# A change to a kernel

A Trainium2 kernel in raw Bass. Each change is traced through the code before it is run; then its result is given, and at the end why.

## The inputs

From the reference program:

~~~python
D_MODEL = 1024
BATCH = 1
SEQ = 256
DEPTH = 2
GRID_W = 64
D_MIX = D_MODEL
GROUP_W = D_MIX // 4
HEAD_DIM = 64
CONV_A_WIDTH = 31
GQA_HEADS = GROUP_W // HEAD_DIM
GQA_KV_HEADS = 2
CHUNK = 128
SGU_GROUPS = GROUP_W // HEAD_DIM
SGU_GROUP_DIM = GROUP_W // SGU_GROUPS
MLA_HEADS = GROUP_W // HEAD_DIM
MLA_Q_LORA = 3 * D_MODEL // 16
MLA_KV_LORA = D_MODEL // 8
MLA_NOPE = 64
MLA_ROPE = 32
MLA_V = GROUP_W // MLA_HEADS
Q_BLOCK = 128
ROPE_THETA = 10000.0
D_FF = 2816
FFN_CONV_WIDTH = 3
DEEPNORM_ALPHA = (2 * DEPTH) ** 0.25
DEEPNORM_BETA = (8 * DEPTH) ** -0.25
LN_EPS = 1e-5
RMS_EPS = 1e-6
SPLIT_SIZES = (2 * GROUP_W,
               GQA_HEADS * HEAD_DIM,
               GQA_KV_HEADS * HEAD_DIM,
               GQA_KV_HEADS * HEAD_DIM,
               2 * GROUP_W,
               MLA_Q_LORA,
               MLA_KV_LORA,
               MLA_ROPE)
D_IN_PROJ = sum(SPLIT_SIZES)
FFN_RESIDUAL = 0.5
SSD_HEADS = 16
SSD_HEAD_DIM = 64
SSD_GROUPS = 2
BLOCK = 128
def setup_inputs(seed=0):
    out = dict(first_inputs(seed))
    for name, value in second_inputs(seed + 1).items():
        if name != "x":
            out[name + "_2"] = value
    return out
def setup_inputs(seed=0):
    import zlib
    import numpy as np
    out = dict(_drawn_inputs(seed))
    spreads = {}
    factors = {'conv_a_b': 6.826,
     'ln_a_g': 8.0,
     'ln_a_b': 8.0,
     'qk_norm_q': 8.0,
     'qk_norm_k': 8.0,
     'sgu_ln_g': 8.0,
     'sgu_ln_b': 8.0,
     'sgu_b': 8.0,
     'mla_q_norm': 8.0,
     'mla_kv_norm': 8.0,
     'ffn_conv_b': 5.047,
     'mem_norm_2': 7.318,
     'mem_knorm_2': 8.0,
     'ssd_conv_b_2': 3.876,
     'attn_bqkv_2': 4.558,
     'attn_qnorm_2': 7.924,
     'attn_knorm_2': 8.0,
     'attn_sinks_2': 117.503,
     'attn_bo_2': 4.145,
     'xattn_norm_2': 8.0,
     'xattn_qnorm_2': 8.0}
    for name, (base, spread) in spreads.items():
        noise = np.random.default_rng([zlib.crc32(name.encode()), seed]).standard_normal(out[name].shape)
        drawn = base * np.exp(spread * noise) if base else spread * noise
        out[name] = __import__('jax').numpy.asarray(drawn.astype(out[name].dtype))
    for name, factor in factors.items():
        out[name] = (out[name] * factor).astype(out[name].dtype)
    return out
~~~

## The kernel

This version passes the check below. Parts that the changes do not touch are left out, as marked.

~~~python
from contextlib import ExitStack
import numpy as np
import concourse.bass as bass
from concourse import mybir
ALU = mybir.AluOpType
ACT = mybir.ActivationFunctionType
F32 = mybir.dt.float32
F32R = mybir.dt.float32r
AX_X = mybir.AxisListType.X
P = 128
T = 256
TT = T // P
D = 1024
KT = D // P
# ... lines 15 to 18 left out
UNIT = 2048
RING = 3
# ... lines 21 to 43 left out
def constants():
# ... lines 45 to 72 left out
    put("mean256", np.full((P, P), 1.0 / 256))
# ... lines 74 to 129 left out
RAW_UNITS = {"mla0": "m0.mv", "mla1": "m1.mv", "pool": "spo3"}
# ... lines 131 to 135 left out
def weight_units():
    units = [(f"mem{j}", 1) for j in range(8)]
    for l in range(2):
        units += [(f"in{l}.{j}", 1) for j in range(8)] + [(f"mla{l}", 4)]
        units += [(f"out{l}.{j}", 1) for j in range(4)]
        units += ffn_units(f"conv{l}")
    for l in range(2):
        units += ffn_units(f"ffn1.{l}")
# ... lines 144 to 150 stand in the diff
    place, landed, q = {}, [0] * RING, 0
    for n, (name, dmas) in enumerate(units):
        landed[n % RING] += 16 * dmas
        raw = name in RAW_UNITS
        place[name] = (n, n % RING, landed[n % RING], None if raw else q)
        q += not raw
# ... lines 157 to 160 left out
    def next(self, sem, k=1):
        key = id(sem)
        self.value[key] = self.value.get(key, 0) + k
        if self.turn is None:
            return self.value[key]
        assert key in self.per, "a semaphore that the loop doesn't declare"
        return self.turn * self.per[key] + self.value[key]
# ... lines 168 to 179 left out
    def claim(self, bank, name):
        self.fills[bank] += 1
        assert name not in self.of, name
        self.of[name] = (bank, self.fills[bank])
        return self.fills[bank]
# ... lines 185 to 218 left out
def mixed_block_kernel(nc, inp, consts, mem_dram, out, upto=None):
# ... lines 220 to 223 left out
    with ExitStack() as ctx:
# ... lines 225 to 228 left out
        bank = [ctx.enter_context(nc.psum_tensor(f"bank{b}", [P, HALF], F32)) for b in range(8)]
        raw = sb("raw", [P, RING, UNIT])
# ... lines 231 to 244 left out
        eps = sb("eps", [P, 2])
# ... lines 246 to 325 left out
        w_v = carve("swa", TT, 256)
        w_sink = carve("swa", 3, 16)
        w_bias = wide[0:1, :, :].rearrange("p a b -> p (a b)")
        x_raw = carve("xat", KT, T)
        x_sq = carve("xat", KT, T)
        x_sd = carve("xat", 4, T, at=0)
# ... lines 332 to 338 left out
        def cst(name):
            a, w = cols[name]
            return con[:, a:a + w]
        def par_col(name, i=0):
            g, at, _ = prow[name]
# ... lines 344 to 353 left out
        bank_full = [sem(f"bank_full{b}") for b in range(8)]
# ... lines 355 to 374 left out
        sq_ready = sem("sq_ready")
        headsd_ready = sem("headsd_ready")
        norm_ready = sem("norm_ready")
# ... lines 378 to 443 left out
        def split_waits(q):
            n, slot, value, _ = place[split_order[q]]
# ... lines 446 to 471 left out
        def _(pe):
            seen = Count()
            mm = pe.matmul
            def claim(b, name):
                n = names.claim(b, name)
                if n >= 2:
                    pe.wait_ge(bank_drained[b], n - 1)
                return bank[b]
            def taken(name):
                b, n = names.of[name]
                pe.wait_ge(bank_drained[b], n)
# ... lines 483 to 487 left out
            def raw_weights(name):
                _, slot, value, _ = place[name]
                pe.wait_ge(landed[slot], value)
                return raw[:, slot, :]
# ... lines 492 to 505 left out
            def feature_major(dst, w, c0, m, first):
                for k in range(KT):
                    stream_tile(k)
                    for p, (s, v) in enumerate(PASSES):
                        ins = first(mm(dst, w[s][:, k, c0:c0 + m], xt[v][:, k, :], start=k == 0 and p == 0,
                                       stop=k == KT - 1 and p == 2))
                return ins
            def token_major(dst, w, tt, c0, n, first, start=True):
                for k in range(KT):
                    stream_tile(k)
                    for p, (s, v) in enumerate(PASSES):
                        ins = first(mm(dst, xt[s][:, k, P * tt:P * tt + P], w[v][:, k, c0:c0 + n],
                                       start=start and k == 0 and p == 0, stop=k == KT - 1 and p == 2))
                return ins
            def pair_fm(unit, b, name):
                w = weights(unit, (KT, 256))
                dst = claim(b, name)
                first = First()
                for j in range(2):
                    ins = feature_major(dst[:, T * j:T * j + T], w, P * j, P, first)
                ins.then_inc(bank_full[b], 1)
# ... lines 527 to 547 left out
            def out_rows(units, tag, bias=None):
# ... lines 549 to 551 left out
                if bias is not None:
                    for tt in range(TT):
                        for h in range(2):
                            mm(bank[4 + 2 * tt + h][:, :], cst("ones")[0:1, :], bias[0:1, HALF * h:HALF * h + HALF],
                               start=True, stop=False)
                for u, unit in enumerate(units):
# ... lines 558 to 560 left out
                    end = u == len(units) - 1
                    for tt in range(TT):
                        for r in range(2):
                            for h in range(2):
                                b = 4 + 2 * tt + h
                                for p, (s, v) in enumerate(PASSES):
                                    ins = first(mm(bank[b][:, :], act[s][:, u % 2, r, P * tt:P * tt + P],
                                                   w[v][:, r, HALF * h:HALF * h + HALF],
                                                   start=u == 0 and r == 0 and p == 0 and bias is None,
# ... lines 570 to 572 left out
            def start():
# ... lines 574 to 583 left out
                turn(memx, "mem")
                turned("mem")
                for j in range(4):
                    pair_fm(f"mem{j}", j % 2, f"memk{j}")
                for j in range(4):
                    pair_tm(f"mem{4 + j}", 2 + j % 2, f"memv{j}")
                wide_norm("mem", mem_k, x_sq)
# ... lines 591 to 602 stand in the diff
            def ffn_any(tag, prev):
                turned(prev)
                have = seen.next(act_split, 0)
                unit_names = [n for n, _ in ffn_units(tag)]
# ... lines 607 to 620 left out
                for tt in range(TT):
                    for h in range(2):
                        claim(4 + 2 * tt + h, f"{tag}.{tt}{h}")
                        mm(bank[4 + 2 * tt + h][:, :], zero[0:1, 0:P], zero[0:1, :], start=True, stop=True)
                def down(k, c, turns, last=False):
# ... lines 626 to 628 left out
                    for tt in range(TT):
                        for j in range(2):
                            for h in range(2):
                                b = 4 + 2 * tt + h
                                for s, v in PASSES:
                                    ins = first(mm(bank[b][:, :], act[s][:, c % 2, j, P * tt:P * tt + P],
# ... lines 635 to 656 left out
            def attention(heads, tag, prob=prob):
                def scores(h, d):
                    b = h % 2
                    claim(b, f"{tag}.s{h}")
                    for t in range(TT):
                        at, n = d["at"][t], d["keys"][t]
                        for c in range(len(d["k"])):
                            ins = mm(bank[b][:, at:at + n], d["q"][t][c], d["k"][c][:, 0:n],
# ... lines 665 to 678 left out
                def values(h, d):
# ... lines 680 to 685 left out
                    for c, v in enumerate(d["v"]):
                        for s in range(TT):
                            q0 = 0 if P * s < d["keys"][0] else P
                            ins = mm(bank[b][r:r + m, T * c + q0:T * c + T], v[s],
# ... lines 690 to 702 left out
            def mixer(l):
# ... lines 704 to 724 left out
                pe.wait_ge(sq_ready, seen.next(sq_ready))
                claim(4, f"{t}.qms")
                mm(bank[4][:, :], cst("mean64"), g_sq[:, 0:2, :], start=True, stop=True).then_inc(bank_full[4], 1)
                claim(5, f"{t}.kms")
                mm(bank[5][:, 0:T], cst("mean64"), g_sq[:, 2, :], start=True, stop=True).then_inc(bank_full[5], 1)
                pe.wait_ge(sq_ready, seen.next(sq_ready))
# ... lines 731 to 733 left out
                mm(bank[6][:, T:2 * T], cst("ones"), m_sq[:, 2, :], start=True, stop=True).then_inc(bank_full[6], 1)
                pe.wait_ge(norm_ready, seen.next(norm_ready))
                claim(4, f"{t}.qrot")
                mm(bank[4][:, :], cst("rot_q"), g_raw[:, 0:2, :], start=True, stop=True).then_inc(bank_full[4], 1)
# ... lines 738 to 783 left out
                mm(bank[6][0:96, 0:T], rot, m_kr[64:96, :], start=True, stop=True).then_inc(bank_full[6], 1)
# ... lines 785 to 798 left out
                for j in range(2):
                    ins = mm(bank[7][:, 0:T], cst("mean256"), a_acc[:, j, :], start=j == 0, stop=j == 1)
# ... lines 801 to 803 left out
                for j in range(2):
                    ins = mm(bank[7][:, 0:T], cst("mean256"), a_sq[:, j, :], start=j == 0, stop=j == 1)
# ... lines 806 to 810 left out
            def ssd():
# ... lines 812 to 814 left out
                for j in range(6):
                    pair_fm(f"ssd{4 + j}", 2 + j % 2, f"sx{j}")
# ... lines 817 to 822 left out
                for k in range(4):
                    pair_fm(f"ssd{11 + k}", 1 if k % 2 == 0 else 4, f"sp{k}")
# ... lines 825 to 827 left out
                mm(bank[0][:, 0:32], cst("upto"), adt, start=True, stop=True)
                mm(bank[0][:, 32:64], cst("ones"), adt, start=True, stop=True)
                for tt in range(TT):
                    ins = mm(bank[0][0:16, 64 + P * tt:64 + P * tt + P], adt[:, 16 * tt:16 * tt + 16], cst("upto"),
# ... lines 832 to 847 left out
                for g in range(2):
                    for tt in range(TT):
                        ins = mm(bank[6][:, T * g + P * tt:T * g + P * tt + P], s_x[:, 8 + g, P * tt:P * tt + P],
# ... lines 851 to 854 left out
                for k in range(4):
# ... lines 856 to 859 left out
                    for j in range(2):
                        for c in range(2):
                            ins = first(mm(bank[b][:, T * j:T * j + T], w[:, 2 * k + c, P * j:P * j + P],
# ... lines 863 to 867 left out
                for g in range(2):
                    claim(2 + g, f"sst{g}")
                    mm(bank[2 + g][:, :], s_btok[:, g, :], s_xs[:, HALF * g:HALF * g + HALF], start=True,
                       stop=True).then_inc(bank_full[2 + g], 1)
                for g in range(2):
                    taken(f"sst{g}")
                    claim(6 + g, f"syo{g}")
                    mm(bank[6 + g][:, :], s_x[:, 10 + g, P:2 * P], s_state[:, g, :], start=True,
                       stop=True).then_inc(bank_full[6 + g], 1)
                pe.wait_ge(xr_ready, seen.next(xr_ready))
                def rows(hp):
                    b = hp % 2
                    claim(b, f"srow{hp}")
                    for e in range(2):
                        h = 2 * hp + e
                        ins = mm(bank[b][:, T * e:T * e + T], wide[0:16, 0 if h < 8 else 1, P * (h % 8):P * (h % 8) + P],
# ... lines 884 to 886 left out
                for g in range(2):
# ... lines 888 to 890 left out
                    for tt in range(TT):
                        b = 4 + tt
                        claim(b, f"syd{g}{tt}")
                        for h in range(8):
                            hh = 8 * g + h
                            ins = mm(bank[b][:, 64 * h:64 * h + 64], s_m[:, h, P * tt:P * tt + P],
                                     s_xr[:, tt, 64 * hh:64 * hh + 64], start=True, stop=True)
                        ins.then_inc(bank_full[b], 1)
                turn(s_xtok, "sy")
# ... lines 900 to 907 stand in the diff
                pe.wait_ge(small_in, SMALL_AT["swa"])
                for tt in range(TT):
                    dst = bank[2][:, 256 * tt:256 * tt + 256]
# ... lines 911 to 929 stand in the diff
                attention(attention_heads("swa", dict(q=w_q, k=w_k, v=w_v, tile=0)), "w", w_prob)
                out_rows([f"swaout{j}" for j in range(4)], "swa.out", bias=w_bias)
            def xattn(l):
# ... lines 933 to 939 stand in the diff
                out_rows([f"xo{l}.{j}" for j in range(4)], f"xo{l}")
            run(dict(start=start, mixer=mixer, norm=norm, convffn=convffn, ffn=ffn, ssd=ssd, swa=swa,
                     xattn=xattn, store=lambda: None))
        @block.scalar
        def _(act):
# ... lines 945 to 948 left out
            def full(name):
                b, n = names.of[name]
                act.wait_ge(bank_full[b], n)
                return bank[b]
            def taken(name):
                b, n = names.of[name]
                act.wait_ge(bank_drained[b], n)
            def drained(name, ins):
                ins.then_inc(bank_drained[names.of[name][0]], 1)
            def copy(dst, src):
                return act.activation(dst, src, ACT.Copy)
            split_next = [0]
            def split():
                q = split_next[0]
                split_next[0] += 1
                slot, value, begun, n = split_waits(q)
                act.wait_ge(landed[slot], value)
                if begun is not None:
                    act.wait_ge(unit_passed, begun)
                copy(w_hi[:, q % RING, 0:n], raw[:, slot, 0:n]).then_inc(hi_ready, 1)
            def split_in_loop(tag, k, turn):
# ... lines 970 to 973 left out
                copy(w_hi[:, q % RING, :], raw[:, slot, :]).then_inc(hi_ready, 1)
            def take_stream(tag, gain, bias=None):
                for b in range(4):
                    full(f"{tag}.t{b}")
                    for j in range(2):
                        k = 2 * b + j
                        ins = act.activation((xt_hi if bias is None else xt_raw)[:, k, :],
                                             bank[b][:, T * j:T * j + T], ACT.Identity,
                                             scale=gain(k), bias=0.0 if bias is None else bias(k))
                    ins.then_inc(xhi_ready, 1)
            def out_rows(units):
                for _ in range(units):
                    split()
            def start():
# ... lines 988 to 993 left out
                for tt in range(TT):
                    step(act.activation(z[:, tt, :], memx[:, tt, :], ACT.Square, accum_out=st[:, tt:tt + 1]))
                    act.activation(st[:, 2 + tt:3 + tt], st[:, tt:tt + 1], ACT.Sqrt, scale=1.0 / D,
                                   bias=eps[:, 1:2]).then_inc(sd_ready, 1)
                for _ in range(2):
                    split()
                for b in range(3):
                    full(f"par{b}")
                    n = min(4, ngroups - 4 * b)
                    drained(f"par{b}", copy(par[:, 4 * b:4 * b + n, :], bank[b][:, 0:P * n]))
                for b in range(3):
                    taken(f"par{b}")
                take_stream("mem", lambda k: par_col("mem_norm_2", k))
                for tt in range(TT):
                    act.wait_ge(var_ready, seen.next(var_ready))
                    act.activation(sd[:, tt:tt + 1], mv[:, tt, 1:2], ACT.Sqrt,
                                   bias=eps[:, 0:1]).then_inc(sd_ready, 1)
                for j in range(9):
                    if j < 8:
                        split()
                    if 1 <= j <= 4:
                        b = full(f"memk{j - 1}")
                        drained(f"memk{j - 1}", copy(mem_k[:, 2 * j - 2:2 * j, :], b[:, :]))
                    elif j > 4:
                        b = full(f"memv{j - 5}")
                        drained(f"memv{j - 5}", copy(mem_v[:, :, 256 * (j - 5):256 * (j - 5) + 256], b[:, :]))
                wide_norm("mem", mem_k)
                take_stream("x0", lambda k: par_col("ln_in_g", k), lambda k: par_col("ln_in_b", k))
            def wide_norm(tag, raw):
# ... lines 1023 to 1033 stand in the diff
                        act.wait_ge(var_ready, seen.next(var_ready))
                        act.activation(sd[:, tt:tt + 1], mv[:, tt, 1:2], ACT.Sqrt,
                                       bias=eps[:, 0:1]).then_inc(sd_ready, 1)
                    if (tag, l) == ("ffn", 1):
# ... lines 1038 to 1043 left out
            def rms_of_stream(tag, l):
                for tt in range(TT):
# ... lines 1046 to 1050 left out
                    step(act.activation(z[:, tt, :], x[:, tt, :], ACT.Square, accum_out=st[:, tt:tt + 1]))
                    act.activation(sd[:, tt:tt + 1], st[:, tt:tt + 1], ACT.Sqrt, scale=1.0 / D,
                                   bias=eps[:, 1:2]).then_inc(sd_ready, 1)
# ... lines 1054 to 1073 left out
            def convffn(l):
                tag = f"conv{l}"
                cw, cb = prow[f"ffn_conv_w{l}a"][0], prow[f"ffn_conv_w{l}b"][0]
                def center(c, name, dst, tile0, turn):
                    b, n = names.of[name]
                    act.wait_ge(bank_full[b], n if turn is None else turn + n)
                    for j in range(2):
                        t = tile0 + 2 * c + j
                        at = bass.ds(44 + t, 1) if turn is None else bass.ds(turn * 4 + 44 + t, 1)
                        ins = act.activation(dst[:, c % 2, j, :], bank[b][:, T * j:T * j + T], ACT.Identity,
                                             scale=par[:, cw, at], bias=par[:, cb, at])
# ... lines 1085 to 1102 left out
            def attention(heads, tag, prob=prob):
                def result(h):
                    d = heads[h]
                    if d["last"]:
                        g = sum(e["last"] for e in heads[:h])
                        b = full(f"{tag}.o{g}")
                        if len(d["v"]) == 2:
                            drained(f"{tag}.o{g}", copy(mix[:, d["tile"]:d["tile"] + 2, :], b[:, :]))
                        else:
                            drained(f"{tag}.o{g}", copy(mix[:, d["tile"], :], b[:, 0:T]))
                for h, d in enumerate(heads):
                    act.wait_ge(max_ready, seen.next(max_ready))
                    b = full(f"{tag}.s{h}")
                    for t in range(TT):
                        at, n = d["at"][t], d["keys"][t]
                        src = b if d["slope"] is None else prob[:, h % prob.shape[1], :]
                        ins = act.activation(prob[:, h % prob.shape[1], at:at + n], src[:, at:at + n], ACT.Exp,
                                             scale=d["scale"], bias=nmax[:, h % 2, t:t + 1],
# ... lines 1121 to 1123 left out
                    else:
                        act.activation(sinkexp[:, h % 2, :], nmax[:, h % 2, :], ACT.Exp,
                                       bias=w_sink[:, 0, h:h + 1]).then_inc(exp_ready, 1)
# ... lines 1127 to 1133 left out
            def turned_probs(h, heads, tag):
                b = full(f"{tag}.p{h}")
                n = sum(heads[h]["keys"])
                drained(f"{tag}.p{h}", copy(prob_t[:, h % 2, 0:n], b[:, 0:n]))
            def mixer(l):
# ... lines 1139 to 1146 left out
                drained(f"{t}.q", copy(g_raw[:, 0:2, :], b[:, :]))
# ... lines 1148 to 1150 left out
                drained(f"{t}.kv", copy(g_v[:, :, :], b[:, T:2 * T]))
                taken(f"{t}.q")
                taken(f"{t}.kv")
                act.activation(g_sq[:, :, :], g_raw[:, :, :], ACT.Square).then_inc(sq_ready, 1)
# ... lines 1155 to 1163 left out
                drained(f"{t}.cq", copy(m_c[0:64, 1, :], b[0:64, T:2 * T]))
# ... lines 1165 to 1167 left out
                drained(f"{t}.ckv", copy(m_kr[64:96, :], b[64:96, T:2 * T]))
                b = full(f"{t}.qms")
                drained(f"{t}.qms", act.activation(g_sd[:, 0:2, :], b[:, :], ACT.Sqrt, bias=eps[:, 1:2]))
                b = full(f"{t}.kms")
                drained(f"{t}.kms", act.activation(g_sd[:, 2, :], b[:, 0:T], ACT.Sqrt, bias=eps[:, 1:2]))
# ... lines 1173 to 1176 left out
                act.activation(m_sq[:, 2, :], m_c[:, 2, :], ACT.Square).then_inc(sq_ready, 1)
                b = full(f"{t}.cms")
                act.activation(m_sd[:, 0, :], b[:, 0:T], ACT.Sqrt, scale=1.0 / 192, bias=eps[:, 1:2])
                drained(f"{t}.cms", act.activation(m_sd[:, 1, :], b[:, T:2 * T], ACT.Sqrt, scale=1.0 / 128,
                                                   bias=eps[:, 1:2]))
                act.wait_ge(var_ready, seen.next(var_ready))
                act.activation(sd[:, 0:TT], mv[:, :, 1], ACT.Sqrt, bias=eps[:, 0:1]).then_inc(sd_ready, 1)
                b = full(f"{t}.sw")
                drained(f"{t}.sw", copy(sgu_wt[:, :, :], b[:, :]))
                for hp in range(2):
                    b = full(f"{t}.mq{hp}")
                    drained(f"{t}.mq{hp}", copy(m_q[0:96, 2 * hp:2 * hp + 2, :], b[0:96, :]))
                for hp in range(2):
                    b = full(f"{t}.mk{hp}")
                    drained(f"{t}.mk{hp}", copy(m_k[0:64, 2 * hp:2 * hp + 2, :], b[0:64, :]))
                b = full(f"{t}.mv")
                drained(f"{t}.mv", copy(m_v[:, :, :], b[:, :]))
                taken(f"{t}.amean")
                act.activation(a_sq[:, :, :], a_acc[:, :, :], ACT.Square).then_inc(asq_ready, 1)
                b = full(f"{t}.avar")
                drained(f"{t}.avar", act.activation(a_sd[:, :], b[:, 0:T], ACT.Sqrt, bias=eps[:, 0:1]))
                act.wait_ge(anorm_ready, seen.next(anorm_ready))
                for j in range(2):
                    ins = act.activation(mix[:, j, :], a_acc[:, j, :], ACT.Silu, scale=par_col("ln_a_g", 2 * l + j),
                                         bias=par_col("ln_a_b", 2 * l + j))
# ... lines 1202 to 1205 left out
            def ssd():
# ... lines 1207 to 1211 left out
                for j in range(6):
                    split()
                    b = full(f"sx{j}")
                    for e in range(2):
                        k = 2 * j + e
                        ins = act.activation(s_x[:, k, :], b[:, T * e:T * e + T], ACT.Identity,
                                             scale=par_col("ssd_conv_w_2", 36 + k), bias=par_col("ssd_conv_b_2", k))
# ... lines 1219 to 1230 left out
                for k in range(4):
# ... lines 1232 to 1238 left out
                    ins = copy(p_u[:, :, POOL_PAD:], b[:, :].rearrange("p (a b) -> p a b", a=2))
                    drained(f"sp{k}", ins)
                for tt in range(TT):
                    for h in range(2):
                        b = full(f"sxt{tt}{h}")
                        drained(f"sxt{tt}{h}", copy(s_xtok[:, tt, HALF * h:HALF * h + HALF], b[:, :]))
                b = full("sbt")
                drained("sbt", copy(s_btok[:, :, :], b[:, 0:2 * P]))
# ... lines 1247 to 1255 left out
                for g in range(2):
                    b = full(f"sst{g}")
                    drained(f"sst{g}", copy(s_state[:, g, :], b[:, :]))
# ... lines 1259 to 1261 left out
                for tt in range(TT):
                    act.wait_ge(y_ready, seen.next(y_ready))
                    for g in range(2):
                        i = 2 * tt + g
                        ins = act.activation(s_xr[:, tt, HALF * g:HALF * g + HALF],
                                             s_xtok[:, tt, HALF * g:HALF * g + HALF],
                                             ACT.Square, accum_out=st[:, 8 + i:9 + i])
                    step(ins)
                    act.activation(st[:, 16 + 2 * tt:18 + 2 * tt], st[:, 8 + 2 * tt:10 + 2 * tt], ACT.Sqrt,
                                   scale=1.0 / HALF, bias=eps[:, 1:2]).then_inc(sd_ready, 1)
# ... lines 1272 to 1276 left out
                                             scale=par_col("ssd_norm_2", k))
                    drained(f"sy.t{b}", ins)
                out_rows(8)
            def activate_xbc(j):
# ... lines 1281 to 1289 stand in the diff
                        ins = act.activation(w_raw[:, k, :], b[:, T * e:T * e + T], ACT.Identity,
                                             bias=par_col("attn_bqkv_2", k))
                    drained(f"w{j}", ins)
# ... lines 1293 to 1319 stand in the diff
                     xattn=xattn, store=lambda: None))
        @block.vector
        def _(dve):
            seen = Count()
# ... lines 1324 to 1326 left out
            def full(name):
                b, n = names.of[name]
                dve.wait_ge(bank_full[b], n)
                return bank[b]
            def taken(name):
                b, n = names.of[name]
                dve.wait_ge(bank_drained[b], n)
            def drained(name, ins):
                ins.then_inc(bank_drained[names.of[name][0]], 1)
# ... lines 1336 to 1346 left out
            def split():
                q = split_next[0]
                split_next[0] += 1
                slot, _, _, n = split_waits(q)
                dve.wait_ge(hi_ready, q + 1)
                tt_(w_lo[:, q % RING, 0:n], raw[:, slot, 0:n], w_hi[:, q % RING, 0:n].bitcast(F32),
                    ALU.subtract).then_inc(unit_split, 1)
            def split_in_loop(tag, k, turn):
# ... lines 1355 to 1357 left out
                tt_(w_lo[:, q % RING, :], raw[:, slot, :], w_hi[:, q % RING, :].bitcast(F32),
# ... lines 1359 to 1363 left out
            def out_rows(units, written):
                def pair(u):
                    written[u]()
                    if u >= 2:
                        dve.wait_ge(unit_passed, place[units[u - 2]][0] + 2)
# ... lines 1369 to 1371 left out
                for u in range(len(units)):
                    split()
                    if u + 2 < len(units):
# ... lines 1375 to 1392 left out
                dve.bn_aggr(mv[:, tt, :], bn[:, tt, :, :]).then_inc(var_ready, 1)
            def center_scale(tt, dst, src):
                dve.wait_ge(sd_ready, seen.next(sd_ready))
                step(dve.reciprocal(rs[:, tt:tt + 1], sd[:, tt:tt + 1]))
# ... lines 1397 to 1402 stand in the diff
                        k = 2 * h + c
                        ins = stt(dst[:, k, :], raw[:, k, :], gain(c), x_sd[:, h, :], ALU.mult, ALU.mult)
                    ins.then_inc(mem_ready if tag == "mem" else norm_ready, 1)
            def start():
                dve.memset(stage[:, :, :], 0.0).then_inc(stage_clear, 1)
                dve.memset(eps[:, 0:1], LN_EPS)
                dve.memset(eps[:, 1:2], RMS_EPS)
# ... lines 1410 to 1419 left out
                for _ in range(2):
# ... lines 1421 to 1423 left out
                take_stream("mem", lambda k: par_col("mem_norm_2", k))
                for tt in range(TT):
                    center_scale(tt, z[:, tt, :], x[:, tt, :]).then_inc(z_ready, 1)
                for _ in range(8):
                    split()
                wide_norm("mem", mem_k, mem_k, lambda c: par_col("mem_knorm_2", c))
# ... lines 1430 to 1576 left out
            def mixer(l):
# ... lines 1578 to 1606 left out
                stt(g_raw[:, 2, :], g_raw[:, 2, :], par_col("qk_norm_k", l), g_sd[:, 2, :],
                    ALU.mult, ALU.mult).then_inc(norm_ready, 1)
                dve.wait_ge(norm_ready, seen.next(norm_ready))
# ... lines 1610 to 1630 left out
                drained(f"{t}.qrot", tt_(g_t[:, :, :], two(b[:, :]), spread(cst("rope_sin"), 2), ALU.mult))
                tt_(g_q[:, :, :], g_raw[:, 0:2, :], spread(cst("rope_cos"), 2), ALU.mult)
                b = full(f"{t}.krot")
                drained(f"{t}.krot", tt_(g_sd[:, 0:2, :], two(b[:, :]), spread(cst("rope_sin"), 2), ALU.mult))
                b = full(f"{t}.kdup")
                drained(f"{t}.kdup", tt_(g_k[:, :, :], two(b[:, :]), spread(cst("rope_cos"), 2), ALU.mult))
# ... lines 1637 to 1645 left out
                drained(f"{t}.mkr", tt_(m_sd[64:96, 0, :], b[64:96, 0:T], cst("mla_sin")[64:96, :], ALU.mult))
# ... lines 1647 to 1666 left out
            def ssd():
# ... lines 1668 to 1700 left out
                for _ in range(3):
# ... lines 1702 to 1720 left out
                def exponent(hp):
# ... lines 1722 to 1724 left out
                    for e in range(2):
                        h = 2 * hp + e
                        for tt in range(TT):
                            at = T * e + P * tt
                            ins = stt(s_seg[:, hp % 2, at:at + P], b[:, at:at + P], s[7][:, 16 * tt + h:16 * tt + h + 1],
                                      cst("after_mask"), ALU.subtract, ALU.add)
# ... lines 1731 to 1775 left out
                        ins = dve.tensor_scalar(mix[:, k, :], bank[b][:, T * j:T * j + T],
                                                par_col("ssd_norm_2", k), None, ALU.mult)
                    drained(f"sy.t{b}", ins)
                out_rows([f"ssdout{j}" for j in range(8)],
# ... lines 1780 to 1790 stand in the diff
                    stt(w_q[:, 2 * j:2 * j + 2, :], w_raw[:, 2 * j:2 * j + 2, :], gain, w_sq[:, 2 * j:2 * j + 2, :],
                        ALU.mult, ALU.mult).then_inc(norm_ready, 1)
                seen.next(norm_ready, 5)
                attention(attention_heads("swa", dict(q=w_q, k=w_k, v=w_v, tile=0)), "w", w_prob)
                def outputs(u):
# ... lines 1796 to 1803 stand in the diff
                out_rows([f"xo{l}.{j}" for j in range(4)],
                         [lambda u=u: taken(f"x{l}.o{u}") for u in range(4)])
            def store():
                for tt in range(TT):
# ... lines 1808 to 1811 left out
        def _(pool):
# ... lines 1813 to 1816 left out
            def full(name):
                b, n = names.of[name]
                pool.wait_ge(bank_full[b], n)
            def load_wide(gain, bias):
                for i, src in enumerate((gain, bias)):
# ... lines 1822 to 1873 left out
            def ssd():
# ... lines 1875 to 1880 left out
                for k, w in enumerate(POOL_WINDOWS):
# ... lines 1882 to 1889 left out
                    for at, n in ((0, POOL_PAD), (POOL_PAD, T - POOL_PAD)):
                        c = POOL_PAD * k
                        count = cst("pool_count")[:, c:c + POOL_PAD] if at == 0 else \
                            cst("pool_count")[:, c + POOL_PAD - 1:c + POOL_PAD]
# ... lines 1894 to 1901 left out
                for tt in range(TT):
                    v = s_xtok[:, tt, :].rearrange("p (h c) -> p h c", c=64)
                    ins = pool.tensor_tensor(out=v, in0=v, in1=s_head[:, 2, :].unsqueeze(2).broadcast_to([P, 16, 64]),
                                             op=ALU.mult)
                ins.then_inc(skip_ready, 1)
                seen.next(z_ready, TT)
            def swa():
                full("w0")
                pool.dma_start(w_bias[0:1, 0:D], inp["attn_bo_2"][0:1, :]).then_inc(small_in, 16)
                pool.dma_start(w_bias[0:1, D:D + 256], inp["attn_bqkv_2"][0:1, 1280:1536]).then_inc(small_in, 16)
                pool.dma_start(w_sink[:, 0, :], inp["attn_sinks_2"][0].partition_broadcast(P)).then_inc(small_in, 16)
            def xattn(l):
                if l == 0:
                    full("xq0.0")
                    for i in range(2):
# ... lines 1917 to 1922 left out
        def _(sp):
# ... lines 1924 to 1927 left out
            def slot(name, n):
                s = place[name][1]
                return raw[:, s, 0:KT * n].rearrange("p (k n) -> p k n", k=KT)
# ... lines 1931 to 1943 left out
            def rows(name, w, r0, nr=2):
                s = turn_for(name)
                sp.dma_start(raw[:, place[name][1], 0:nr * w.shape[1]].rearrange("p (r n) -> p r n", r=nr),
                             w[r0:r0 + nr * P, :].rearrange("(r p) n -> p r n", p=P)).then_inc(s, 16)
            def start():
# ... lines 1949 to 1952 left out
                for j in range(8):
                    columns(f"mem{j}", inp["mem_wkv_2"], 256 * j, 256)
            def mixer(l):
# ... lines 1956 to 1962 left out
                sp.dma_start(raw[:, k, 0:384], inp["mla_w_uq"][l, 0:P, :]).then_inc(s, 16)
                sp.dma_start(raw[0:64, k, 384:768], inp["mla_w_uq"][l, P:192, :]).then_inc(s, 16)
                sp.dma_start(raw[:, k, 768:1280], inp["mla_w_ukv"][l]).then_inc(s, 16)
                sp.dma_start(raw[:, k, 1280:1792].rearrange("p (g q) -> p g q", g=4),
# ... lines 1967 to 1969 left out
            def stream_ffn(tag, w_up, w_down):
                up = w_up.rearrange("(k p) n -> p k n", p=P)
                down = w_down.rearrange("(r p) n -> p r n", p=P)
                _, s0, _, q0 = place[f"{tag}.gate0"]
                columns(f"{tag}.gate0", w_up, 0, 256)
                columns(f"{tag}.up0", w_up, DFF, 256)
                def load(k, i, dst_rows, src):
                    s = (s0 + k) % RING
                    sp.wait_ge(unit_split, q0 + k - RING + 1 if i is None else i * 6 + q0 + k - RING + 1)
                    sp.dma_start(raw[:, s, :].rearrange("p (a b) -> p a b", a=dst_rows), src).then_inc(landed[s], 16)
# ... lines 1980 to 1990 left out
            def ssd():
# ... lines 1992 to 1997 left out
                s = turn_for("pool")
                sp.dma_start(raw[:, place["pool"][1], :].rearrange("p (k n) -> p k n", k=8),
                             inp["pool_w_2"][0].rearrange("k (c p) n -> p (k c) n", p=P)).then_inc(s, 16)
# ... lines 2001 to 2007 stand in the diff
            def xattn(l):
                for j in range(4):
                    columns(f"xq{l}.{j}", inp["xattn_wq_2"][l], 256 * j, 256)
# ... lines 2011 to 2046 left out
~~~

## The check

Each version is built for the chip and then run in the instruction-level simulator with its race detector on. The run must end, and the outputs must be finite and agree with the reference within bounds. A version can fail by a data race, a semaphore race, a deadlock, NaN or inf, wrong values, a read of memory that it has not written, or a refusal by the build. The simulator fills memory that was never written with NaN and refuses most reads of bytes that still belong to an earlier tile.

## Change 1, to the kernel above

~~~diff
--- before.py
+++ after.py
@@ -144,7 +144,7 @@
         if l == 0:
             units += [(f"ssd{j}", 1) for j in range(15)] + [("pool", 1)] + [(f"ssdout{j}", 1) for j in range(8)]
         else:
-            units += [(f"qkv{j}", 1) for j in range(6)] + [(f"swaout{j}", 1) for j in range(4)]
+            units += [(f"qkv{j}", 1) for j in (4, 5, 0, 1, 2, 3)] + [(f"swaout{j}", 1) for j in range(4)]
         units += [(f"xq{l}.{j}", 1) for j in range(4)] + [(f"xo{l}.{j}", 1) for j in range(4)]
         units += ffn_units(f"ffn2.{l}")
     units.append(("spare", 1))
@@ -591,12 +591,14 @@
                 turn(z, "x0")
             def wide_norm(tag, raw, sq):
                 for h in range(4):
-                    pe.wait_ge(sq_ready, seen.next(sq_ready))
-                    b = 4 + h % 2
-                    claim(b, f"{tag}.ms{h}")
-                    for c in range(2):
-                        ins = mm(bank[b][:, 0:T], cst("mean256"), sq[:, 2 * h + c, :], start=c == 0, stop=c == 1)
-                    ins.then_inc(bank_full[b], 1)
+                    mean_squares(tag, sq, h)
+            def mean_squares(tag, sq, h):
+                pe.wait_ge(sq_ready, seen.next(sq_ready))
+                b = 4 + h % 2
+                claim(b, f"{tag}.ms{h}")
+                for c in range(2):
+                    ins = mm(bank[b][:, 0:T], cst("mean256"), sq[:, 2 * h + c, :], start=c == 0, stop=c == 1)
+                ins.then_inc(bank_full[b], 1)
             def norm(tag, l):
                 if (tag, l) != ("ffn", 1):
                     turn(z, f"{tag}{l}")
@@ -900,8 +902,7 @@
                 out_rows([f"ssdout{j}" for j in range(8)], "ssd.out")
             def swa():
                 turned("mix_norm_21")
-                for j in range(5):
-                    pair_fm(f"qkv{j}", j % 2, f"w{j}")
+                pair_fm("qkv4", 0, "w4")
                 w = weights("qkv5", (KT, 256))
                 claim(2, "wv")
                 first = First()
@@ -911,19 +912,26 @@
                     first(mm(dst, cst("ones")[0:1, :], w_bias[0:1, D:D + 256], start=True, stop=False))
                     ins = token_major(dst, w, tt, 0, 256, first, start=False)
                 ins.then_inc(bank_full[2], 1)
-                for j in range(5):
+                def mean_squares_of(j):
                     pe.wait_ge(sq_ready, seen.next(sq_ready))
                     b = 4 + j % 2
                     claim(b, f"wms{j}")
                     mm(bank[b][:, :], cst("mean64"), w_sq[:, 2 * j:2 * j + 2, :], start=True,
                        stop=True).then_inc(bank_full[b], 1)
-                pe.wait_ge(norm_ready, seen.next(norm_ready, 5))
+                mean_squares_of(4)
+                pair_fm("qkv0", 0, "w0")
+                pe.wait_ge(norm_ready, seen.next(norm_ready))
                 for kt in range(2):
                     claim(6 + kt, f"wk{kt}")
                     for v in range(2):
                         ins = mm(bank[6 + kt][:, T * v:T * v + T], cst(f"dup{v}"), w_q[:, 8 + kt, :],
                                  start=True, stop=True)
                     ins.then_inc(bank_full[6 + kt], 1)
+                for j in range(1, 4):
+                    pair_fm(f"qkv{j}", j % 2, f"w{j}")
+                    mean_squares_of(j - 1)
+                mean_squares_of(3)
+                pe.wait_ge(norm_ready, seen.next(norm_ready, 4))
                 for kt in range(2):
                     taken(f"wk{kt}")
                 taken("wv")
@@ -933,7 +941,9 @@
                 turned(f"xattn_norm_2{l}")
                 for j in range(4):
                     pair_fm(f"xq{l}.{j}", j % 2, f"xq{l}.{j}")
-                wide_norm(f"xn{l}", x_raw, x_sq)
+                    if j >= 1:
+                        mean_squares(f"xn{l}", x_sq, j - 1)
+                mean_squares(f"xn{l}", x_sq, 3)
                 pe.wait_ge(norm_ready, seen.next(norm_ready, 4))
                 pe.wait_ge(mem_in, 32)
                 attention(attention_heads("mem", dict(q=x_q, k=mem_k, v=mem_v)), f"x{l}")
@@ -1023,11 +1033,15 @@
                 for h in range(4):
                     if tag == "mem":
                         taken(f"memk{h}")
-                    act.activation(x_sq[:, 2 * h:2 * h + 2, :], raw[:, 2 * h:2 * h + 2, :],
-                                   ACT.Square).then_inc(sq_ready, 1)
+                    squares(raw, h)
                 for h in range(4):
-                    b = full(f"{tag}.ms{h}")
-                    drained(f"{tag}.ms{h}", act.activation(x_sd[:, h, :], b[:, 0:T], ACT.Sqrt, bias=eps[:, 1:2]))
+                    deviation(tag, h)
+            def squares(raw, h):
+                act.activation(x_sq[:, 2 * h:2 * h + 2, :], raw[:, 2 * h:2 * h + 2, :],
+                               ACT.Square).then_inc(sq_ready, 1)
+            def deviation(tag, h):
+                b = full(f"{tag}.ms{h}")
+                drained(f"{tag}.ms{h}", act.activation(x_sd[:, h, :], b[:, 0:T], ACT.Sqrt, bias=eps[:, 1:2]))
             def norm(tag, l):
                 if tag in ("mix", "ffn"):
                     for tt in range(TT):
@@ -1281,9 +1295,7 @@
                 taken(f"sx{j}")
                 act.activation(s_x[:, 2 * j:2 * j + 2, :], s_x[:, 2 * j:2 * j + 2, :], ACT.Silu).then_inc(xbc_ready, 1)
             def swa():
-                split()
-                for j in range(5):
-                    split()
+                def projected(j):
                     b = full(f"w{j}")
                     for e in range(2):
                         k = 2 * j + e
@@ -1293,27 +1305,42 @@
                     taken(f"w{j}")
                     act.activation(w_sq[:, 2 * j:2 * j + 2, :], w_raw[:, 2 * j:2 * j + 2, :],
                                    ACT.Square).then_inc(sq_ready, 1)
-                b = full("wv")
-                drained("wv", copy(w_v[:, :, :], b[:, :]))
-                for j in range(5):
+                def deviation_of(j):
                     b = full(f"wms{j}")
                     drained(f"wms{j}", act.activation(w_sq[:, 2 * j:2 * j + 2, :], b[:, :], ACT.Sqrt,
                                                       bias=eps[:, 1:2]))
+                split()
+                split()
+                projected(4)
+                split()
+                b = full("wv")
+                drained("wv", copy(w_v[:, :, :], b[:, :]))
+                deviation_of(4)
+                split()
+                projected(0)
                 for kt in range(2):
                     b = full(f"wk{kt}")
                     drained(f"wk{kt}", copy(w_k[:, 2 * kt:2 * kt + 2, :], b[:, :]))
+                for j in range(1, 4):
+                    if j < 3:
+                        split()
+                    projected(j)
+                    deviation_of(j - 1)
+                deviation_of(3)
                 attention(attention_heads("swa", dict(q=w_q, k=w_k, v=w_v, tile=0)), "w", w_prob)
                 out_rows(4)
             def xattn(l):
                 split()
-                for j in range(4):
+                for j in range(5):
                     if j < 3:
                         split()
-                    b = full(f"xq{l}.{j}")
-                    drained(f"xq{l}.{j}", copy(x_raw[:, 2 * j:2 * j + 2, :], b[:, :]))
-                for j in range(4):
-                    taken(f"xq{l}.{j}")
-                wide_norm(f"xn{l}", x_raw)
+                    if j < 4:
+                        b = full(f"xq{l}.{j}")
+                        drained(f"xq{l}.{j}", copy(x_raw[:, 2 * j:2 * j + 2, :], b[:, :]))
+                        taken(f"xq{l}.{j}")
+                        squares(x_raw, j)
+                    if j >= 1:
+                        deviation(f"xn{l}", j - 1)
                 attention(attention_heads("mem", dict(q=x_q, k=mem_k, v=mem_v)), f"x{l}")
                 out_rows(4)
             run(dict(start=start, mixer=mixer, norm=norm, convffn=convffn, ffn=ffn, ssd=ssd, swa=swa,
@@ -1397,6 +1424,8 @@
                 return dve.tensor_scalar(dst, src, mv[:, tt, 0:1], rs[:, tt:tt + 1], ALU.subtract, ALU.mult)
             def wide_norm(tag, raw, dst, gain):
                 for h in range(4):
+                    if tag != "mem" and h < 2:
+                        split()
                     taken(f"{tag}.ms{h}")
                     step(dve.reciprocal(x_sd[:, h, :], x_sd[:, h, :]))
                     for c in range(2):
@@ -1780,11 +1809,14 @@
                          [lambda b=b: taken(f"sy.t{b}") for b in range(4)]
                          + [lambda k=k: taken(f"spo{k}") for k in range(4)])
             def swa():
-                for _ in range(6):
+                for _ in range(2):
                     split()
                 dve.wait_ge(small_in, SMALL_AT["swa"])
                 step(dve.tensor_scalar(w_sink[:, 1, :], w_sink[:, 0, :], -1.0, None, ALU.mult))
-                for j in range(5):
+                split()
+                for j in (4, 0, 1, 2, 3):
+                    if j < 3:
+                        split()
                     taken(f"wms{j}")
                     step(dve.reciprocal(w_sq[:, 2 * j:2 * j + 2, :], w_sq[:, 2 * j:2 * j + 2, :]))
                     gain = par_col("attn_qnorm_2" if j < 4 else "attn_knorm_2")
@@ -1796,8 +1828,8 @@
                     return lambda: [taken(f"w.o{2 * u + j}") for j in range(2)]
                 out_rows([f"swaout{j}" for j in range(4)], [outputs(u) for u in range(4)])
             def xattn(l):
-                for _ in range(4):
-                    split()
+                split()
+                split()
                 wide_norm(f"xn{l}", x_raw, x_q, lambda c: par_col("xattn_qnorm_2", 2 * l + c))
                 seen.next(norm_ready, 4)
                 attention(attention_heads("mem", dict(q=x_q, k=mem_k, v=mem_v)), f"x{l}")
@@ -1906,7 +1938,7 @@
                 ins.then_inc(skip_ready, 1)
                 seen.next(z_ready, TT)
             def swa():
-                full("w0")
+                full("w4")
                 pool.dma_start(w_bias[0:1, 0:D], inp["attn_bo_2"][0:1, :]).then_inc(small_in, 16)
                 pool.dma_start(w_bias[0:1, D:D + 256], inp["attn_bqkv_2"][0:1, 1280:1536]).then_inc(small_in, 16)
                 pool.dma_start(w_sink[:, 0, :], inp["attn_sinks_2"][0].partition_broadcast(P)).then_inc(small_in, 16)
@@ -2001,7 +2033,7 @@
                 for j in range(8):
                     rows(f"ssdout{j}", inp["even_out_proj_2"][0], 2 * P * j)
             def swa():
-                for j in range(6):
+                for j in (4, 5, 0, 1, 2, 3):
                     columns(f"qkv{j}", inp["attn_wqkv_2"][0], 256 * j, 256)
                 for j in range(4):
                     rows(f"swaout{j}", inp["attn_wo_2"][0], 2 * P * j)
~~~

### Trace

1. The diff, hunk by hunk.
 - `weight_units`: qkv units listed as 4, 5, 0, 1, 2, 3.
 - PE `wide_norm`: its body becomes `mean_squares` (banks 4 and 5, `sq_ready`).
 - PE `swa`: w4 in bank 0, wv in bank 2, wms4 in bank 4, w0 in bank 0, wk0/wk1 in banks 6/7, then w1..w3 interleaved with wms0..wms3; `norm_ready` is waited as 1, then 4.
 - PE `xattn`: ms(j-1) follows xq(j), ms3 last.
 - ACT: helpers `squares` and `deviation`; `swa` and `xattn` interleaved.
 - DVE `wide_norm`: two splits move inside; `swa` uses order 4,0,1,2,3 with splits between; `xattn` keeps two splits in front.
 - Pool: `full("w4")`. SP: qkv loads in the new order.

2. Does each party use the same unit order? `place` gives n, slot, landed value and q in list order. With base n=N, qkv4=N, qkv5=N+1, qkv0=N+2, qkv1=N+3, qkv2=N+4, qkv3=N+5. SP issues 4,5,0,1,2,3, and PE calls `pair_fm("qkv4")`, `weights("qkv5")`, `qkv0`, then `range(1, 4)`. ACT and DVE take splits by counter. The orders agree, and each slot's landed value belongs to the right DMA.

3. Split counts in `swa`. ACT: two, one after `projected(4)`, one after `deviation_of(4)`, then j=1 and j=2: 6. DVE: two, one after the sink step, then j=0,1,2 (j=4 and j=3 fail `j < 3`): 6. In `xattn`, ACT has 1 + 3 = 4; DVE has 2 plus h=0 and h=1, because the tag is `xn{l}`: 4. For tag `mem` the new condition is false, so `start` keeps its 8. No later unit is shifted.

4. Can an ACT split wait for a PE unit that itself needs ACT later? With RING = 3, a split of q overwrites the w_hi slot of q-3. qkv0 reuses the slot of the unit before qkv4, over once PE begins qkv4. qkv1 reuses qkv4's slot, which needs qkv5 begun. qkv2 reuses qkv5's, which needs qkv0 begun. qkv3 reuses qkv0's, which needs qkv1 begun. `split_waits` is only partly printed, but PE reaches the beginning of each of these units without work that ACT does after that split.

5. Does the swa start block around the small DMAs? PE's wv needs `w_bias`; Pool issues it after `full("w4")`, which needs only the split of qkv4. DVE does qkv0 and qkv1 before waiting on `small_in`. PE finishes w4 without `small_in`, Pool sends, and DVE and PE continue. PE's own wait for the bias sits in lines between hunks, in front of the `w_bias` read. No cycle.

6. The middle of `swa`. ACT `projected(4)` raises `sq_ready`; PE runs wms4 after wv. ACT copies wv, then `deviation_of(4)` drains bank 4. DVE has split qkv0, takes wms4, writes `w_q[:, 8:10, :]` with `attn_knorm_2` and raises `norm_ready` by 1. PE does qkv0 and waits for that 1. It then fills banks 6 and 7 from `w_q[:, 8 + kt, :]`, exactly the tiles written. ACT does `projected(0)` before the wk copies, and PE w0 precedes wk, so neither side is inverted.

7. The trips j=1..3. PE w1 needs the DVE split of qkv1, placed before `taken("wms0")`; good. ACT `projected(1)` squares tiles 2:4, while PE wms0 uses the earlier `sq_ready`. `deviation_of(0)` waits for wms0, which PE issues after w1. DVE then finishes j=0. ACT at j=2 does `projected(2)` and `deviation_of(1)`; DVE finishes j=1; PE w3 runs. Last trip: wms2 after w3, then wms3 after `projected(3)`. ACT raises sq for 4,0,1,2,3 and PE consumes in that order. `norm_ready` reaches base+5 and PE waits base+1, then base+5; DVE's later `seen.next(norm_ready, 5)` advances the same amount.

8. PSUM reuse. Bank 0 holds w4, w0, w2; bank 1 w1, w3; bank 4 wms4, wms0, wms2; bank 5 wms1, wms3. `claim` waits for `n - 1` drains. w0 needs w4 drained, done in `projected(4)`; w2 needs w0 drained; wms0 needs wms4 drained by `deviation_of(4)`; wms2 needs wms0, drained at ACT j=1. Fill numbers are made when PE is traced and looked up by name, so the other engines follow the new order. No two engines share a bank unordered.

9. SBUF hazards in swa. `deviation_of(j)` overwrites `w_sq` tiles 2j:2j+2 after `full(wms{j})`, raised by the matmul that read them. DVE inverts them after `taken(wms{j})`. `w_raw` is written before its square on ACT, with `taken(w{j})` as the completion wait (the Trainium skill's VectorE page shows why a same-engine read-after-write needs one, ScalarE accumulator case included). DVE reads it downstream of wms. `w_k` is written earlier than before, while later `w_raw` tiles are still coming; the printed `w_v` carve gives no offset, and the lines for `w_raw`, `w_sq` and `w_k` are left out.

10. `xattn`. PE: xq0, xq1, ms0, xq2, ms1, xq3, ms2, ms3. ACT j=1 waits xq1, squares tiles 2:4, then deviation 0. DVE does three splits, takes ms0, writes `x_q` 0:2, does the fourth, takes ms1. PE ms0 needs only the splits of xq0 and xq1, ms1 also that of xq2. ACT's xq3 split reuses xq0's slot, which needs xq1 begun. ACT's last trip j=4 does only deviation 3. All four `norm_ready` rises are waited.

11. `x_sd = carve("xat", 4, T, at=0)` raises a question: does an early `deviation` overwrite something live? The base of that area is in left-out lines. If it lies over `x_sq`, deviation h writes tile h: tile 0 after ms0, tile 1 after ms1 is waited, tile 2 after ms2; each has been read, and squares for 2h+2 and 2h+3 never meet it. Lying over `x_raw` would already destroy tile 0 before DVE reads it in the old sequence, so that layout does not fit the working kernel. What else could lie there is not printed.

12. Pool's `full("w4")` is the first swa projection, so the writes into `wide` and `w_sink` keep the position after the normalised stream is complete.

13. Forecast: counts, cycles and bank claims all close. The riskiest new accesses are the early `w_q` tiles 8 and 9 read for wk, closed by `pe.wait_ge(norm_ready, seen.next(norm_ready))`, and the early `x_sd` writes, closed by `full(f"{tag}.ms{h}")` as far as the printed layout goes. A pass is expected, with a residue of doubt on hidden aliasing.

Verdict before the run: it passes the check (chance of passing: 84 in 100).

### Result

The version passed the check.

## Why change 1 passed

A near version deadlocked:

~~~text
DeadlockException: Deadlock detected!
simulate(): machine quiescent with 46 timeline(s) still parked — deadlock:
  core 0 I-11765: parked on SemWait { wait: SyncWait { sync_type: semaphore, id: 103, ant_name: Some("hi_ready"), wait_mode: sem_ge_imm, wait_value: Some(232), wait_reg: None }, receive_overhead_ns: 7 }
  core 0 I-12437: parked on SemWait { wait: SyncWait { sync_type: semaphore, id: 111, ant_name: Some("bank_full0"), wait_mode: sem_ge_imm, wait_value: Some(73), wait_reg: None }, receive_overhead_ns: 8 }
[cut]
~~~

From that version to this one:

~~~diff
--- before.py
+++ after.py
@@ -1939,5 +1939,5 @@
                 seen.next(z_ready, TT)
             def swa():
-                full("w0")
+                full("w4")
                 pool.dma_start(w_bias[0:1, 0:D], inp["attn_bo_2"][0:1, :]).then_inc(small_in, 16)
                 pool.dma_start(w_bias[0:1, D:D + 256], inp["attn_bqkv_2"][0:1, 1280:1536]).then_inc(small_in, 16)
~~~

The riskiest spot is the bias that PE adds for `wv`. Pool's `swa` loads it with `pool.dma_start(w_bias[0:1, D:D + 256], ...)`, and only after its `full(...)`. PE now runs `pair_fm("qkv4", 0, "w4")`, then `wv` with `w_bias[0:1, D:D + 256]`, and only later `pair_fm("qkv0", 0, "w0")`. PE's wait for the bias, `pe.wait_ge(small_in, SMALL_AT["swa"])`, is printed in the kernel between the hunks, before that read.

With `full("w4")`, Pool needs only a projection that precedes `wv`, so the DMAs go out and PE continues. With `full("w0")`, PE waits for the bias, Pool waits for `w0`, and `w0` stands behind `wv` on PE: a cycle. DVE also stops. The near run ended in a deadlock. Its wait on `bank_full0` for 73 fits `w0`, whose bank is 0, and is likely Pool's wait; the message names neither engine nor fill, and the `hi_ready` wait for 232 is not pinned. The two versions differ only in that `full` line, which ties the cause to it.

In the kernel before the change `full("w0")` was safe because `w0` was the first projection, ahead of `wv`. The deciding rule comes from the code: PE issues `w4`, `wv`, `w0` in order, and a wait there holds everything behind it.

On a chip. No chip run of this version is shown, and a pass in the simulator leaves that open.

The trace in hindsight. The forecast was right. Step 5 decided it: Pool issues the bias after `full("w4")`, which precedes `wv` on PE, and DVE reaches its `small_in` wait only after two splits. The recount agrees: six splits in `swa` and four in `xattn` on both ACT and DVE, and five rises of `norm_ready` against waits for 1 and 4. Step 4 rested partly on the unprinted rest of `split_waits`, and steps 9 and 11 on unprinted carve bases; the PE bias wait of step 5 is printed in the kernel. The pass settles, for the simulator, that the early `w_k` and `x_sd` writes meet nothing live.

To carry over. When projections are reordered on one engine, check every wait on another engine that names one of them as the signal to start a load, and confirm that the named projection still precedes the first reader of that load.
